# A change to a kernel

A Trainium2 kernel in raw Bass. Each change is traced through the code before it is run; then its result is given, and at the end why.

## The inputs

From the reference program:

~~~python
D_MODEL = 1024
BATCH = 1
SEQ = 512
DEPTH = 2
GRID_W = 64
CTX_LEN = 256
N_EVEN = (DEPTH + 1) // 2
N_ODD = DEPTH // 2
RNN_WIDTH = D_MODEL // 2
LRU_HEADS = 8
LRU_HEAD_DIM = RNN_WIDTH // LRU_HEADS
LRU_CONV = 4
LRU_C = 8.0
LRU_A_MIN = 0.9
LRU_A_MAX = 0.999
HYENA_WIDTH = D_MODEL // 2
HYENA_ORDER = 2
HYENA_SHORT_CONV = 3
FILTER_EMB = 33
FILTER_HIDDEN = 64
HYENA_DECAY_TARGET = 1e-2
HYENA_FAST_PCT = 0.3
HYENA_SLOW_PCT = 1.5
HYENA_SHIFT = 0.05
IN_WIDTH = 2 * RNN_WIDTH + (HYENA_ORDER + 1) * HYENA_WIDTH
CONF_KERNEL = 31
N_EXPERTS = 16
EC_CAPACITY = 2
EXPERT_FF = 1024
N_MOD = 6
EPS = 1e-6
DEPTH_2 = 1
N_MIXERS = 4
MIX_WIDTH = 256
HEAD_DIM = 64
N_HEADS = 4
NORM_EPS = 1e-6
NEG_INF = -1e30
GDN_CONV = 4
GDN_CHUNK = 64
SG_CHUNK = 128
SG_GROUPS = 4
SG_GROUP_DIM = MIX_WIDTH // SG_GROUPS
RWKV_DECAY_RANK = 64
RWKV_A_RANK = 64
RWKV_GN_EPS = 64e-5
RW_WIDTH = 3 * MIX_WIDTH + RWKV_DECAY_RANK + RWKV_A_RANK
NSA_KV_DIM = HEAD_DIM
NSA_CMP_LEN = 32
NSA_SEL_BLOCK = 64
def setup_inputs(seed=0):
    out = dict(first_inputs(seed))
    for name, value in second_inputs(seed + 1).items():
        if name != "x":
            out[name + "_2"] = value
    return out
def setup_inputs(seed=0):
    import zlib
    import numpy as np
    out = dict(_drawn_inputs(seed))
    spreads = {}
    factors = {'conv_a_b': 2.772,
     'lru_br': 51.932,
     'lru_bi': 27.395,
     'conv_b_b': 6.671,
     'filt_freq': 2.904,
     'cf_b1': 8.0,
     'cf_dw_b': 7.293,
     'cf_ln_b': 8.0,
     'cf_b2': 8.0,
     'sg_ln_gain_2': 4.685,
     'sg_ln_bias_2': 32.819,
     'sg_b_s_2': 3.004,
     'rw_w_up_2': 3.293,
     'rw_a0_2': 5.545,
     'rw_k_k_2': 136.26,
     'rw_k_a_2': 3.283,
     'rw_gn_bias_2': 8.0,
     'nsa_cmp_pos_2': 4.99,
     'gdn_norm_2': 2.736,
     'rw_gn_gain_2': 2.978}
    for name, (base, spread) in spreads.items():
        noise = np.random.default_rng([zlib.crc32(name.encode()), seed]).standard_normal(out[name].shape)
        drawn = base * np.exp(spread * noise) if base else spread * noise
        out[name] = jnp.asarray(drawn.astype(out[name].dtype))
    for name, factor in factors.items():
        out[name] = (out[name] * factor).astype(out[name].dtype)
    return out
~~~

## The kernel

This version passes the check below. Parts that the changes do not touch are left out, as marked.

~~~python
import itertools
import math
import numpy as np
import concourse.bass as bass
from concourse import mybir
F32 = mybir.dt.float32
ALU = mybir.AluOpType
ACT = mybir.ActivationFunctionType
AXX = mybir.AxisListType.X
P = 128
T = 512
D = 1024
KD = D // P
# ... lines 14 to 26 left out
GRID_W = 64
# ... lines 28 to 39 left out
VEC = [("norm1_g", 16), ("norm2_g", 16), ("b_mod", 96), ("conv_a_w", 16), ("conv_a_b", 4),
# ... lines 41 to 53 left out
CONST = [("ident", 128), ("ones", 128), ("sign", 128), ("signs", 1), ("blk1", 128), ("i64", 64), ("strict", 64), ("incl", 64),
# ... lines 55 to 63 left out
def shape_constants():
# ... lines 65 to 70 left out
    put("ones", np.ones((P, P)))
# ... lines 72 to 104 left out
def head_constants():
    p, j = np.arange(P)[:, None], np.arange(32)[None, :]
    sums = [(j // 8 == i) * (j % 8 // 4 == p // 64) for i in range(4)]
    rows = [p % 32 == 8 * i + 4 * (np.arange(P)[None, :] // 64) for i in range(4)]
    return np.concatenate(sums + rows + [p // 32 == np.arange(4)[None, :]], 1).astype(np.float32)
# ... lines 110 to 135 left out
class Kernel:
    def __init__(self, nc, a, known):
        self.nc, self.a, self.known, self.counted = nc, a, known, {}
        self.sems, self.count = {}, {}
        sb = lambda name, shape: nc.alloc_sbuf_tensor(name, shape, F32)
# ... lines 141 to 147 left out
        self.MOD = sb("mods", [P, 2, 48, 2])
        self.SM = sb("small", [P, 64])
        self.mrow = sb("mod_rows", [P, 512])
        self.RT = self.mrow[:, :].rearrange("p (i t) -> p i t", t=P)
        self.RS = [self.R, self.SQ[:, 0, :]]
        self.GA = sb("gains", [P, 5, 8])
        self.cs = sb("cond", [P, KD, 32])
        self.LW = sb("lru_state", [P, 2, 4])
        self.SPL = sb("lru_rate", [P, 3, 8])
        self.bank = [nc.alloc_psum_tensor(f"bank{i}", [P, 512], F32) for i in range(8)]
        self.base = -(-nc.sbuf_base // 32) * 32
    def sem(self, name):
        if name not in self.sems:
            self.sems[name] = self.nc.alloc_semaphore(name)
            self.count[name] = 0
        return self.sems[name]
    def up(self, sem, name=None, step=1):
        s = self.sem(sem)
        self.count[sem] += step
        if name is not None:
            assert name not in self.counted, name
            self.counted[name] = (sem, self.count[sem])
        return s, step
    def at(self, name):
        sem, value = self.known[name] if self.known else ("vector", 1)
        return self.sem(sem), value
    def vec(self, ins, name=None):
        ins.then_inc(*self.up("vector", name))
        self.nc.vector.wait_ge(self.sems["vector"], self.count["vector"])
# ... lines 177 to 182 stand in the diff
        return self.nc.tensor.transpose(out, in_, self.con("ident", 0, n, 0, n))
    def here(self, name, engine):
        self.sem(engine)
        self.counted[f"{name}.{engine}"] = (engine, self.count[engine])
    def vector_of(self, name, i=0, n=1, parts=P):
        o = VOFF[name] + i
        return self.V[0:parts, o:o + n]
    def con(self, name, i=0, n=None, p0=0, p1=P):
        o = COFF[name] + i
        return self.C[p0:p1, o:o + (n if n is not None else dict(CONST)[name] - i)]
    def blocks(self, name, i):
        return self.a[name][i].rearrange("p (k c) -> p k c", c=P)
class Place:
    def __init__(self, nc, at):
        self.nc, self.next = nc, at
    def sb(self, name, shape):
        t = self.nc.alloc_sbuf_tensor_at(name, shape, F32, offset=self.next)
        self.next += -(-4 * math.prod(shape[1:]) // 32) * 32
        assert self.next <= self.nc.sbuf_usable_end, name
        return t
    def then(self):
        return Place(self.nc, self.next)
# ... lines 205 to 222 left out
def most_of(filler):
    for n in itertools.count():
# ... lines 225 to 227 left out
def strips_tensor(k, name, c, kd, src, b):
    t = k.nc.tensor
    t.wait_ge(*k.at(f"{name}.sq{c}"))
    for g in range(4):
        ins = k.mm(k.bank[b][32 * g:32 * g + 32, 0:P], k.con("ones", 0, 32), src[:, g * P:(g + 1) * P], c == 0, c == kd - 1)
    ins.then_inc(*k.up("tensor", f"{name}.sum{c}"))
def square_scalar(k, name, c, dst, src, ready, scale=1.0):
    k.nc.scalar.wait_ge(*k.at(ready))
    k.act(k.nc.scalar.activation(dst, src, ACT.Square, scale=scale), f"{name}.sq{c}")
def root_table_scalar(k):
    k.act(k.nc.scalar.activation(k.SM[:, 63:64], k.con("ones", 0, 1), ACT.Sqrt))
# ... lines 239 to 245 left out
def apart_vector(k, name, i=0, rows=None, strip="strip"):
    rows = k.RT[:, i, :] if rows is None else rows
    k.vec(k.nc.vector.tensor_tensor(fm3(k.RS[i][:, :], 4), rows.unsqueeze(1).broadcast_to([P, 4, P]),
                                    k.con(strip).unsqueeze(2).broadcast_to([P, 4, P]), ALU.mult), f"{name}.strips")
# ... lines 250 to 253 left out
def spread_tensor(k, name, b, i=0):
    t = k.nc.tensor
    t.wait_ge(*k.at(f"{name}.strips"))
    k.mm(k.bank[b][:, :], k.con("ones"), k.RS[i][:, :]).then_inc(*k.up("tensor", f"{name}.spread"))
# ... lines 258 to 261 left out
        k.vec(v.scalar_tensor_tensor(out=dst(c), in0=src(c), scalar=k.GA[:, slot, c:c + 1], in1=k.bank[b][:, :],
                                     op0=ALU.mult, op1=ALU.mult), f"{name}.scaled{c}")
def rms_tensor(k, name, kd, n, b=7):
    for c in range(kd):
        k.nc.tensor.wait_ge(*k.at(f"{name}.sq{c}"))
        k.mm(k.bank[b][:, 0:n], k.con("ones"), k.SQ[:, c % 2, 0:n], c == 0, c == kd - 1).then_inc(
            *k.up("tensor", f"{name}.sum{c}"))
        yield
def all_steps(stream):
    for _ in stream:
        pass
def modulate_scalar(k, name, shift, dst):
    for c in range(KD):
        k.nc.scalar.wait_ge(*k.at(f"{name}.scaled{c}"))
        k.act(k.nc.scalar.activation(dst(c), dst(c), ACT.Identity, bias=shift(c)), f"{name}.shifted{c}")
def gain_vector(k, slot, norm, off, layer, scale_chunk, r=0):
    v = k.nc.vector
    k.vec(v.tensor_scalar(k.GA[:, slot, :], k.MOD[:, layer, scale_chunk:scale_chunk + 8, r], 1.0, None, ALU.add))
    k.vec(v.tensor_tensor(k.GA[:, slot, :], k.GA[:, slot, :], k.vector_of(norm, off, 8), ALU.mult))
def project_sync(k, name, sources, free=(None, None)):
    all_steps(project_steps(k, name, sources, free))
# ... lines 283 to 380 left out
    def add(x, y, e, done=None):
# ... lines 382 to 407 left out
def dwconv_vector(k, dst, src, n, wname, w0, stride, ntap, lead, bname=None, b0=0, name=None):
    v, last = k.nc.vector, [j for j in range(ntap) if j != lead][-1]
    bias = None if bname is None else k.vector_of(bname, b0)
    if bias is None:
        k.vec(v.tensor_scalar(dst[:, 0:n], src[:, 0:n], k.vector_of(wname, w0 + lead * stride), None, ALU.mult))
    else:
        k.vec(v.tensor_scalar(dst[:, 0:n], src[:, 0:n], k.vector_of(wname, w0 + lead * stride), bias, ALU.mult, ALU.add))
    for j in range(ntap):
        d = j - lead
        if d:
            lo, hi = max(0, -d), min(n, n - d)
            k.vec(v.scalar_tensor_tensor(out=dst[:, lo:hi], in0=src[:, lo + d:hi + d], scalar=k.vector_of(wname, w0 + j * stride),
                                         in1=dst[:, lo:hi], op0=ALU.mult, op1=ALU.add), name if j == last else None)
# ... lines 421 to 434 left out
        k.vec(v.scalar_tensor_tensor(out=tmp3, in0=tmp3, scalar=1.0 / d, in1=tmp2, op0=ALU.add, op1=ALU.mult))
    k.vec(v.scalar_tensor_tensor(out=tmp, in0=tmp3, scalar=1.0, in1=tmp, op0=ALU.add, op1=ALU.mult))
    k.vec(v.tensor_scalar(x, x, 0.0, None, ALU.max))
    k.vec(v.scalar_tensor_tensor(out=x, in0=tmp, scalar=2.0, in1=x, op0=ALU.mult, op1=ALU.add), f"{name}.softplus")
def softplus_scalar(k, name, x, tmp):
# ... lines 440 to 442 left out
    k.act(s.activation(tmp, tmp, ACT.Exp, scale=-1.0), f"{name}.exp")
ROWS = [(layer, n) for layer in range(2) for n in range(24)]
NEARLY = 4 * KD
def adaln_sync(k, wm, lo, hi, free=()):
    p, slots = k.nc.sync, wm.shape[1]
    for n in range(lo, hi):
        layer, j = ROWS[n]
        if n - slots >= lo:
            p.wait_ge(*k.at(f"ad.row{n - slots}"))
        elif n - lo < len(free):
            p.wait_ge(*k.at(free[n - lo]))
        src = k.a["w_mod"][layer].rearrange("(k p) c -> k p c", p=P)[j % KD][:, (j // KD) * 2048:(j // KD + 1) * 2048]
        p.dma_start(wm[:, (n - lo) % slots, :], src).then_inc(*k.up(f"wm{lo}_{(n - lo) % slots}", f"ad.w{n}", 16))
        yield
def adaln_tensor(k, wm, cs, lo, hi, rows):
    t, slots = k.nc.tensor, wm.shape[1]
    for n in range(lo, hi):
        g, c = n // KD, n % KD
        t.wait_ge(*k.at(f"ad.w{n}"))
        if c == 0 and g >= 2:
            t.wait_ge(*k.at(f"ad.mods{g - 2}"))
        for q in range(4):
            ins = k.mm(k.bank[4 + g % 2][32 * q:32 * q + 32, :], cs[:, c, :], wm[:, (n - lo) % slots, 512 * q:512 * q + 512],
                       c == 0, c == KD - 1)
        ins.then_inc(*k.up("tensor", f"ad.row{n}"))
        if c == 4 and n > lo + KD:
            turned_tensor(k, g - 1, rows)
        yield
    turned_tensor(k, hi // KD - 1, rows)
    yield
def turned_tensor(k, g, rows):
    k.nc.tensor.wait_ge(*k.at("consts"))
    k.nc.tensor.wait_ge(*k.at(f"ad.rows{g}"))
    for j in range(4):
        ins = k.turn(k.bank[4 + g % 2][:, j * P:(j + 1) * P], rows[:, j * P:(j + 1) * P])
    ins.then_inc(*k.up("tensor", f"ad.turned{g}"))
def adaln_vector(k, lo, hi):
    v = k.nc.vector
    for n in range(lo, hi):
        g, c = n // KD, n % KD
        if c == 6 and n > lo + KD:
            mods_vector(k, g - 1)
        if c == KD - 1:
            rows_vector(k, g, k.mrow)
        yield
    mods_vector(k, hi // KD - 1)
    yield
def rows_vector(k, g, rows):
    k.nc.vector.wait_ge(*k.at(f"ad.row{KD * g + KD - 1}"))
    k.vec(k.nc.vector.tensor_copy(rows[:, :], k.bank[4 + g % 2][:, :]), f"ad.rows{g}")
def mods_vector(k, g):
    v, layer, i = k.nc.vector, g // 3, g % 3
    v.wait_ge(*k.at(f"ad.turned{g}"))
    turned = k.bank[4 + g % 2][:, :].rearrange("p (j q r) -> p q j r", q=4, r=32)
    bias = k.vector_of("b_mod", 48 * layer + 16 * i, 16).rearrange("p (q j) -> p q j", q=4)
# ... lines 498 to 503 stand in the diff
class Filters:
    def __init__(self, at):
        self.wm = at.sb("wmod", [P, 3, 2048])
        self.w3 = at.sb("filt_w3", [P, 4, RW])
# ... lines 508 to 517 left out
class Mixer:
    def __init__(self, k):
        at = Place(k.nc, k.base)
        self.kf = at.sb("spectrum", [P, 2, 9, RW])
        self.gw = at.sb("lru_w", [P, 16, P])
        self.filters = Filters(at.then())
        late = at.then()
        self.fw = late.sb("dft", [P, 2, 2 * T])
        self.inv = late.sb("idft", [P, 8, T // 2])
        self.pr = late.sb("proj", [P, 20, T])
        lru = late.then()
        self.slot = lru.sb("lru_slots", [P, 2, 2, 3, T])
        more = lru.then()
# ... lines 531 to 536 stand in the diff
        k.mixed = lru.next
        top = Place(k.nc, (k.nc.sbuf_usable_end - 4 * (KD * TC + TC)) // 32 * 32)
        self.xc = top.sb("ctx", [P, KD, TC])
        self.rc = top.sb("ctx_rms", [P, TC])
        self.ra = k.SQ[:, :, :].rearrange("p s (c t) -> p (s c) t", c=2)
        self.wm = k.X[:, :, :].rearrange("p (s c) t -> p s (c t)", s=2)
# ... lines 543 to 557 left out
def filter_hidden_tensor(k, f, layer):
    t = k.nc.tensor
    t.wait_ge(*k.at(f"sp.w{layer + 1}"))
    if layer:
# ... lines 562 to 566 left out
def zeros_tensor(k, m, count):
    for _ in range(count):
        k.mm(k.bank[7][:, :], m.gw[:, 0, :], m.gw[:, 4:8, :].rearrange("p a b -> p (a b)"))
def opening_tensor(k, m, f, first, second):
    t = k.nc.tensor
    t.wait_ge(*k.at("lru.clear"))
    zeros_tensor(k, m, 1)
    filter_hidden_tensor(k, f, 0)
    t.wait_ge(*k.at("cond"))
# ... lines 576 to 586 left out
    all_steps(rms_tensor(k, "rc", KD, TC, 7))
    next(first)
    all_steps(taps)
    t.wait_ge(*k.at("sp.row0"))
    for c, _ in enumerate(rms_tensor(k, "rx", KD, T, 6)):
# ... lines 592 to 594 left out
    for j, _ in enumerate(bins_tensor(k, f, 0)):
        if j == 1:
            all_steps(first)
        if j in (3, 5, 7, 8):
            next(second)
    for _ in taps_tensor(k, f, 1):
# ... lines 601 to 603 left out
    t, bank = k.nc.tensor, k.bank
# ... lines 605 to 620 left out
def bins_tensor(k, f, o):
    t, bank = k.nc.tensor, k.bank
    t.wait_ge(*k.at(f"sp.parts{o}.1"))
    for j in range(9):
# ... lines 625 to 627 left out
        if j < 8:
# ... lines 629 to 631 left out
            if j < 2:
                ins = k.mm(b[:, :], k.con("sign", 0, P, 0, 1), f.edge[:, :], False, True)
        else:
            for n in range(2):
                k.mm(b[0:1, :], k.con("signs"), f.parts[:, 0, n, :], n == 0, False)
            ins = k.mm(b[0:1, :], k.con("ones", 0, 1, 0, 1), f.edge[:, :], False, True)
        ins.then_inc(*k.up("tensor", f"sp.bins{o}.{j}"))
        yield
def sine_vector(k, ps, layer, dst, name):
    v, f = k.nc.vector, k.vector_of(f"filt_freq{layer}", parts=FHID)
    k.vec(v.tensor_scalar(dst, ps, k.vector_of(f"filt_b{layer + 1}", parts=FHID), f, ALU.add, ALU.mult))
# ... lines 643 to 646 left out
    k.vec(v.scalar_tensor_tensor(out=dst, in0=q, scalar=-c1, in1=dst, op0=ALU.mult, op1=ALU.add))
    k.vec(v.scalar_tensor_tensor(out=dst, in0=q, scalar=-(2 * math.pi - c1), in1=dst, op0=ALU.mult, op1=ALU.add))
    k.vec(v.tensor_scalar(dst, dst, 3.1415925, -3.1415925, ALU.min, ALU.max), name)
def opening_vector(k, m, f):
    v, bank, SPL = k.nc.vector, k.bank, k.SPL
    k.vec(v.memset(k.cs[:, :, :], 0.0), "cond.clear")
    k.vec(v.memset(f.w3[FHID:P, :, :], 0.0), "sp.clear")
    k.vec(v.memset(m.gw[:, :, :], 0.0), "lru.clear")
    k.vec(v.memset(f.hid[FHID:P, 1, :], 0.0))
    k.vec(v.memset(f.hid[FHID:FHID + 1, 1, :], 1.0), "sp.ones")
    v.wait_ge(*k.at("vecs"))
    k.vec(v.tensor_scalar(SPL[:, 0, :], k.vector_of("lru_lam", 0, 8), -1.0, None, ALU.mult), "rate.in")
# ... lines 659 to 675 left out
    all_steps(taps)
    inverse_vector(k, "rc", TC, m.rc)
    mean_vector(k, "rx", KD, T, k.R, 6)
    rows_vector(k, 0, k.mrow)
# ... lines 680 to 687 left out
    all_steps(taps_vector(k, f, 1))
# ... lines 689 to 700 left out
    v, bank, q, parts = k.nc.vector, k.bank, f.q, f.parts
# ... lines 702 to 719 left out
    k.vec(k.nc.vector.scalar_tensor_tensor(out=dst, in0=src, scalar=k.GA[:, slot, c:c + 1], in1=r, op0=ALU.mult, op1=ALU.mult),
          f"{name}.scaled{c}")
def opening_scalar(k, m, f):
# ... lines 723 to 725 left out
    s.wait_ge(*k.at("cond.clear"))
# ... lines 727 to 782 left out
        ins = k.mm(k.bank[b][:, :], k.W[:, n % 2, c, :], k.H[:, c, :], c == 0, c == KD - 1)
# ... lines 784 to 790 left out
        ins = k.mm(k.bank[6][:, 0:TC], k.W[:, n % 2, c, :], m.xc[:, c, :], c == 0, c == KD - 1)
# ... lines 792 to 797 left out
def unit_tensor(k, m, u):
    t, bank = k.nc.tensor, k.bank
    c, n, x, _, _ = unit_of(m, u)
# ... lines 801 to 806 left out
def unit_scalar(k, m, u):
    s, bank = k.nc.scalar, k.bank
# ... lines 809 to 812 left out
    for d in range(2):
        k.act(s.activation(tmp[:, d, :], bank[2 * d][:, 0:n], ACT.Sigmoid, bias=k.vector_of("lru_br", d * KR + c)))
        k.act(s.activation(q[:, d, 1, :], bank[2 * d + 1][:, 0:n], ACT.Sigmoid, bias=k.vector_of("lru_bi", d * KR + c)),
              f"lu{u}.gates" if d else None)
    for d in range(2):
        j = d * KR + c
        k.act(s.activation(q[:, d, 0, :], tmp[:, d, :], ACT.Tanh, scale=k.SPL[:, 1, j:j + 1]))
        k.act(s.activation(tmp[:, d, :], tmp[:, d, :], ACT.Exp, scale=k.SPL[:, 2, j:j + 1]))
    for d in range(2):
        k.act(s.activation(q[:, d, 2, :], q[:, d, 0, :], ACT.Sqrt, scale=-1.0), f"lu{u}.root{d}")
# ... lines 823 to 827 left out
    k.vec(v.scalar_tensor_tensor(out=s, in0=a, scalar=1.0, in1=s, op0=ALU.add, op1=ALU.mult))
    k.vec(v.scalar_tensor_tensor(out=h, in0=a, scalar=1.0, in1=h, op0=ALU.add, op1=ALU.mult))
# ... lines 830 to 846 left out
def hyena_turn_tensor(k, m, o):
    t, bank = k.nc.tensor, k.bank
# ... lines 849 to 855 left out
    ins.then_inc(*k.up("tensor", f"hy{o}.turned"))
def hyena_turn_scalar(k, m, o):
    k.nc.scalar.wait_ge(*k.at(f"hy{o}.turned"))
# ... lines 859 to 862 left out
    t, bank = k.nc.tensor, k.bank
# ... lines 864 to 874 left out
    v, bank, kf, sd = k.nc.vector, k.bank, m.kf, m.sd
# ... lines 876 to 888 left out
    t, bank = k.nc.tensor, k.bank
# ... lines 890 to 897 left out
def hyena_out_vector(k, m, o, c):
    v, z, b = k.nc.vector, m.pr[:, 8 + c, :], k.bank[c]
    front, back = z[:, 0:T // 2], z[:, T - 1:T // 2 - 1:-1]
    bias = k.vector_of("filt_bias", 4 * o + c)
    v.wait_ge(*k.at(f"hy{o}.back{c}"))
    k.vec(v.scalar_tensor_tensor(out=front, in0=front, scalar=bias, in1=b[:, 0:TC], op0=ALU.mult, op1=ALU.add))
    k.vec(v.scalar_tensor_tensor(out=back, in0=back, scalar=bias, in1=b[:, 0:TC], op0=ALU.mult, op1=ALU.add))
# ... lines 905 to 908 left out
    return k.W[:, i, :, :] if i < 2 else m.we[:, :, :]
def out_sync(k, m, experts):
    p = k.nc.sync
    for i in range(KD):
# ... lines 913 to 918 stand in the diff
                unit_sync(k, experts, n)
        p.wait_ge(*k.at(f"in{18 + i}.mm" if i < 2 else "in19.mm" if i == 2 else f"wo.mm{i - 3}"))
        p.dma_start(out_weights(k, m, i % 3), k.blocks("w_out", i)).then_inc(*k.up(f"wo{i % 3}", f"wo.w{i}", 16))
def out_half_tensor(k, m, i, q):
    for c in range(4 * q, 4 * q + 4):
        ins = k.mm(k.bank[4 + i % 4][:, :], out_weights(k, m, i % 3)[:, c, :], m.pr[:, 4 + c, :], c == 0, c == KD - 1)
    return ins
def out_tensor(k, m, experts):
    t = k.nc.tensor
# ... lines 928 to 933 stand in the diff
        if i >= 3:
            t.wait_ge(*k.at(f"wo.w{i}"))
            if i >= 4:
                t.wait_ge(*k.at(f"wo.out{i - 4}"))
# ... lines 938 to 942 left out
def out_vector(k, m, experts):
    v = k.nc.vector
    router_vector(k, experts)
    v.wait_ge(*k.at("x.again"))
    for i in range(KD):
# ... lines 948 to 955 stand in the diff
    rows = adaln_sync(k, m.filters.wm, KD, 2 * KD, [f"ad.row{n}" for n in (6, 7, 5)])
    for _ in range(3):
        next(rows)
    p.wait_ge(*k.at("lru.clear"))
    p.dma_start(m.gw[0:64, :, 0:64], a["lru_w"][0]).then_inc(*k.up("lru_w0", "lru.w0", 16))
    p.dma_start(m.gw[64:128, :, 64:128], a["lru_w"][1]).then_inc(*k.up("lru_w1", "lru.w1", 16))
    block_sync(k, 0)
    block_sync(k, 1)
    all_steps(rows)
    p.wait_ge(*k.at(f"ad.row{2 * KD - 1}"))
    p.dma_start(m.fw[:, :, :], a["dft"].rearrange("p (k t) -> p k t", k=2)).then_inc(*k.up("dft", "hy.dft", 16))
    p.dma_start(m.inv[:, :, :], a["idft"].rearrange("p (k t) -> p k t", k=8)).then_inc(*k.up("idft", "hy.idft", 16))
    rows = adaln_sync(k, m.wm, 2 * KD, NEARLY)
    p.wait_ge(*k.at(f"mx.scaled{KD - 1}"))
    next(rows)
    next(rows)
# ... lines 972 to 980 stand in the diff
def mixer0_tensor(k, m, experts):
    t = k.nc.tensor
    first = adaln_tensor(k, m.filters.wm, k.cs, 0, KD, k.mrow)
    second = adaln_tensor(k, m.filters.wm, k.cs, KD, 2 * KD, k.mrow)
    opening_tensor(k, m, m.filters, first, second)
# ... lines 986 to 992 stand in the diff
        if n == 1:
            all_steps(bins_tensor(k, m.filters, 1))
        if n:
            unit_tensor(k, m, n - 1)
        else:
            all_steps(second)
    for n in range(KR, 16):
# ... lines 1000 to 1018 stand in the diff
def mixer0_vector(k, m, experts):
# ... lines 1020 to 1026 stand in the diff
                      f"cc.conv{n}")
        v.wait_ge(*k.at(f"in{n}.mm"))
        dwconv_vector(k, m.pr[:, KR + n, :], k.bank[7][:, :], T, "conv_a_w", n, KR, 4, 1, "conv_a_b", n, f"cx.conv{n}")
        if n >= 2:
            for d in range(2):
# ... lines 1032 to 1035 left out
    for n in range(KR, 16):
        v.wait_ge(*k.at(f"in{n}.mm"))
        c = n - KR
        dwconv_vector(k, m.pr[:, 8 + c, :], k.bank[6 + n % 2][:, :], T, "conv_b_w", c, 12, 3, 1, "conv_b_b", c, f"in{n}.out")
        if c < KR:
# ... lines 1041 to 1060 stand in the diff
    v.wait_ge(*k.at("consts.more"))
    fence(k, "layer0", "vector")
def gated_vector(k, m, c):
    k.nc.vector.wait_ge(*k.at(f"in{16 + c}.out"))
# ... lines 1065 to 1084 left out
class Experts:
    def __init__(self, k, layer):
        L, at = f"_{layer}", Place(k.nc, k.base)
        self.layer, self.name = layer, f"e{layer}"
# ... lines 1089 to 1096 left out
        self.pt, self.tok = k.R, k.mrow
# ... lines 1098 to 1107 left out
        self.rg = (at if layer else top).sb("router_gain" + L, [P, KD + 1, 32])
# ... lines 1109 to 1112 left out
        assert layer == 0 or late.next <= k.nc.sbuf_usable_end
# ... lines 1114 to 1117 left out
        up = [(i, q, e, j) for i in range(NPAIR) for e in range(2) for j in range(2) for q in (1, 3)]
# ... lines 1119 to 1125 left out
def router_sync(k, m):
    k.nc.sync.dma_start(m.rt[:, :, :], k.a["router"][m.layer].rearrange("p (k e) -> p k e", k=KD)).then_inc(
        *k.up("router", f"{m.name}.router", 16))
def unit_sync(k, m, n, h=None):
    i, q, e, j = m.order[n]
    src, dst = k.a[f"exp_w{q}"][m.layer].rearrange("e j p (k f) -> e j p k f", k=4)[2 * i + e, j], m.ring[n % NRING]
# ... lines 1132 to 1157 left out
def router_vector(k, m):
    v = k.nc.vector
    gain_vector(k, 2, "norm2_g", 8 * m.layer, m.layer, 32)
# ... lines 1161 to 1163 left out
    shift = k.MOD[:, m.layer, 24:24 + KD, 0].unsqueeze(2).broadcast_to([P, KD, NE])
# ... lines 1165 to 1168 left out
def route_sums_tensor(k, m, c, squares):
# ... lines 1170 to 1177 left out
    if c == 0:
        ins = k.mm(b[:, P:P + NE], k.con("ones"), m.sh[:, :], False, True)
    ins.then_inc(*k.up("tensor", f"{m.name}.n.sum{c}"))
def route_tensor(k, m):
    t, bank, name = k.nc.tensor, k.bank, m.name
# ... lines 1183 to 1187 left out
        ins = k.turn(bank[2][0:NE, n * P:(n + 1) * P], m.pb[:, n, :])
# ... lines 1189 to 1205 left out
def route_scalar(k, m):
    s, bank, name = k.nc.scalar, k.bank, m.name
    s.wait_ge(*k.at(f"{name}.mean"))
    k.act(s.activation(m.rs[:, :], m.rs[:, :], ACT.Sqrt), f"{name}.root")
    k.act(s.activation(k.SM[:, 62:63], k.con("ones", 0, 1), ACT.Exp))
    s.wait_ge(*k.at(f"{name}.centred"))
    k.act(s.activation(m.pb[:, :, :], m.pb[:, :, :], ACT.Exp), f"{name}.exp")
    for n in range(NT):
        for h in range(2):
            s.wait_ge(*k.at(f"{name}.h_tm{n}.{h}"))
            k.act(s.activation(m.ht[:, n, 512 * h:512 * h + 512], bank[4 + (2 * n + h) % 4][:, :], ACT.Identity,
                               scale=m.rs[:, n:n + 1]), f"{name}.ht{n}.{h}")
        s.dma_start(k.a[f"rows{m.layer}"][n * P:(n + 1) * P, :], m.ht[:, n, :]).then_inc(*k.up(f"{name}.rows{n}", f"{name}.kept{n}", 16))
def route_vector(k, m):
    v, bank, name, SM = k.nc.vector, k.bank, m.name, k.SM
# ... lines 1221 to 1264 left out
        ins = k.mm(b[:, 0:NE + 1], picked(m, i)[:, n, :, :].rearrange("p e c -> p (e c)"), m.told[:, n, :], n == 0, n == NT - 1)
# ... lines 1266 to 1281 left out
def rows_pool(k, m):
# ... lines 1283 to 1285 left out
    for i in range(NPAIR - NFETCH, NPAIR):
# ... lines 1287 to 1289 left out
        g.indirect_dma_start(rows_of(m, i), None, k.a[f"rows{m.layer}"], bass.IndirectOffsetOnAxis(m.place[:, 0:1], 0)).then_inc(
# ... lines 1291 to 1304 left out
def gather_scalar(k, m, i, h):
    k.nc.scalar.wait_ge(*k.at(f"{m.name}.gather{i}.{h}"))
    for c in range(4 * h, 4 * h + 4):
        k.act(k.nc.scalar.activation(m.xs[:, c, :], k.bank[6 + h][:, (c % 4) * P:(c % 4 + 1) * P], ACT.Identity,
                                     bias=k.MOD[:, m.layer, 24 + c, 0:1], scale=k.GA[:, 2, c:c + 1]),
# ... lines 1310 to 1333 left out
    t, bank = k.nc.tensor, k.bank
    t.wait_ge(*k.at(f"{m.name}.hs{i}.{e}"))
    for c in range(4):
        ins = k.turn(bank[2 + e][:, c * P:(c + 1) * P], m.hs[:, e, c * P:(c + 1) * P])
# ... lines 1338 to 1355 left out
        k.vec(v.scalar_tensor_tensor(out=k.X[:, c, :], in0=k.bank[4 + c % 2][:, :], scalar=k.MOD[:, m.layer, 40 + c, 0:1],
                                     in1=k.X[:, c, :], op0=ALU.mult, op1=ALU.add), f"{m.name}.add{i}.{c}")
# ... lines 1358 to 1372 left out
    t, bank = k.nc.tensor, k.bank
# ... lines 1374 to 1447 left out
        at = Place(k.nc, k.base)
        self.wm = at.sb("cf_wmod", [P, 14, 2048])
# ... lines 1450 to 1452 left out
        self.rows = at.sb("cf_rows", [P, 512])
        self.fast = Pairs(k, Place(k.nc, k.base + 8 * 8192), "c2", ((0, 1), (6, 7)))
def mixer1_sync(k, m, experts):
    rows, slots = adaln_sync(k, m.wm, NEARLY, len(ROWS)), m.wm.shape[1]
    for i, _ in enumerate(project_steps(k, "c1", [k.blocks("cf_w1", c + KD * q) for c in range(KD) for q in range(2)])):
# ... lines 1458 to 1464 left out
    k.nc.sync.wait_ge(*k.at(f"ad.row{NEARLY + 7}"))
# ... lines 1466 to 1468 left out
    k.nc.sync.wait_ge(*k.at(f"ad.row{len(ROWS) - 1}"))
# ... lines 1470 to 1472 left out
    t, bank = k.nc.tensor, k.bank
    spread_tensor(k, "c0", 2)
    rows = adaln_tensor(k, m.wm, k.cs, NEARLY, len(ROWS), m.rows)
# ... lines 1476 to 1479 left out
    for _ in range(KD):
# ... lines 1481 to 1522 left out
def mixer1_vector(k, m, experts):
    v, bank, u, gs = k.nc.vector, k.bank, m.u, m.gs
# ... lines 1525 to 1527 left out
    rows, half = T // GRID_W, (CF_K - 1) // 2
    tap = lambda d, c: k.vector_of("cf_dw_w", (half + d) * KD + c)
    for i in range(KD):
# ... lines 1531 to 1538 left out
        for d in range(-(rows - 1), rows):
            if d:
                lo, hi = max(0, -d * GRID_W), min(T, T - d * GRID_W)
# ... lines 1542 to 1559 left out
    v.wait_ge(*k.at(f"ad.row{len(ROWS) - 1}"))
# ... lines 1561 to 1570 left out
        at = Place(k.nc, k.base)
# ... lines 1572 to 1587 left out
        self.at, self.til, self.qt, self.aq, self.kh = (d.sb("delta_" + n, [P, 4, T]) for n in ("at", "til", "qt", "aq", "kh"))
        self.bv, self.aak, self.ark, self.vv, self.kv = (d.sb("delta_" + n, [P, 2, T]) for n in ("bv", "aak", "ark", "v", "kv"))
        self.lam = d.sb("delta_lam", [P, 4, NCH])
        self.z3, self.up = self.ys[:, 4, :], self.ys[:, 5, 0:256]
# ... lines 1592 to 1610 left out
        self.wm = self.pj[:, 8:12, :].rearrange("p (s k) t -> p s (k t)", s=2).rearrange("p s (k c) -> p s k c", c=P)
# ... lines 1612 to 1694 left out
        rows = m.pj[:, 2 * i:2 * i + 2, :].rearrange("p e t -> p (e t)")
# ... lines 1696 to 1733 left out
        k.vec(v.scalar_tensor_tensor(out=y, in0=lw, scalar=k.vector_of("rw_mu_2", c), in1=y, op0=ALU.mult, op1=ALU.add),
              f"rw.mixed{c}")
# ... lines 1736 to 1772 left out
        self.rows = k.SQ
# ... lines 1774 to 1798 left out
        ins = k.mm(b[:, :], w[:, c, :], k.H[:, c, :], c == 0, c == KD - 1)
# ... lines 1800 to 1839 left out
def open_scalar(k, g, j):
    s, row = k.nc.scalar, g.rows[:, j % 2, :]
# ... lines 1842 to 1845 left out
    s.dma_start(k.a["gates"][j], row).then_inc(*k.up(f"gate{j % 2}", f"gates.stored{j}", 16))
# ... lines 1847 to 1951 left out
def head_sums_tensor(k, name, after, src, b):
    k.nc.tensor.wait_ge(*k.at(after))
    k.mm(k.bank[b][:, :], k.con("blk1"), src).then_inc(*k.up("tensor", name))
# ... lines 1955 to 1959 left out
        ins = k.mm(k.bank[b][32 * g:32 * g + 32, 0:P], m.heads[:, 32 * i:32 * i + 32], src[:, g * P:(g + 1) * P], i == 0, last)
# ... lines 1961 to 1977 left out
def head_square_scalar(k, name, after, dst, src, scale=1.0):
    k.nc.scalar.wait_ge(*k.at(after))
    k.act(k.nc.scalar.activation(dst, src, ACT.Square, scale=scale), name)
# ... lines 1981 to 1983 left out
    k.vec(v.scalar_tensor_tensor(out=x, in0=k.bank[b][:, :], scalar=-1.0 / HD, in1=x, op0=ALU.mult, op1=ALU.add),
          f"{name}.centred{i}")
# ... lines 1986 to 1988 left out
    k.vec(v.scalar_tensor_tensor(out=x, in0=x, scalar=gain, in1=k.bank[b][:, :], op0=ALU.mult, op1=ALU.mult), f"{name}.scaled{i}")
# ... lines 1990 to 1995 left out
def to_rows_tensor(k, name, b, src, dst=HALVES):
# ... lines 1997 to 1999 left out
    ins.then_inc(*k.up("tensor", f"{name}.turned"))
    yield
def to_rows_scalar(k, name, b, dst):
    yield
    k.nc.scalar.wait_ge(*k.at(f"{name}.turned"))
# ... lines 2005 to 2007 left out
def gdn_prepare_tensor(k, m, filler):
    t, bank, PJ, SL = k.nc.tensor, k.bank, m.pj, m.sl
# ... lines 2010 to 2022 left out
    for p in range(2):
# ... lines 2024 to 2026 left out
        k.mm(bank[1][:, :], k.con("selb", p * P, P, 32, 36), SL[32:36, :]).then_inc(*k.up("tensor", f"gp{p}.spread"))
        yield
        yield
        for _ in range(5 - 2 * p):
# ... lines 2031 to 2058 left out
        for _ in range(5 - 2 * p):
# ... lines 2060 to 2065 left out
    v, bank, PJ, SL, SM = k.nc.vector, k.bank, m.pj, m.sl, k.SM
# ... lines 2067 to 2094 left out
        k.vec(v.scalar_tensor_tensor(out=m.til[:, p, :], in0=key, scalar=-1.0, in1=B, op0=ALU.mult, op1=ALU.mult))
# ... lines 2096 to 2103 left out
        k.vec(v.scalar_tensor_tensor(out=E, in0=E, scalar=-1.0, in1=BB, op0=ALU.mult, op1=ALU.mult))
# ... lines 2105 to 2139 left out
    t, bank, PJ = k.nc.tensor, k.bank, m.pj
# ... lines 2141 to 2174 left out
    s, bank, PJ = k.nc.scalar, k.bank, m.pj
# ... lines 2176 to 2195 left out
        k.act(s.activation(L, L, ACT.Exp, scale=-1.0), f"rp{p}.exp2")
# ... lines 2197 to 2201 left out
def rwkv_prepare_vector(k, m):
# ... lines 2203 to 2207 left out
    for p in range(2):
# ... lines 2209 to 2239 left out
        v.wait_ge(*k.at(f"rp{p}.vv.turned"))
# ... lines 2241 to 2316 left out
def levels_tensor(k, m, d):
    t = k.nc.tensor
    for p in range(4):
# ... lines 2320 to 2326 left out
        ins.then_inc(*k.up("tensor", f"lv0.turned{p}"))
# ... lines 2328 to 2353 left out
def levels_vector(k, m, d):
# ... lines 2355 to 2358 left out
    for p in range(4):
        v.wait_ge(*k.at(f"lv0.turned{p}"))
# ... lines 2361 to 2446 left out
def spatial_tensor(k, m, filler):
# ... lines 2448 to 2461 left out
    for n in range(NT):
# ... lines 2463 to 2466 left out
        ins.then_inc(*k.up("tensor", f"sp.turned{n}"))
# ... lines 2468 to 2501 left out
def spatial_vector(k, m):
# ... lines 2503 to 2511 left out
    for n in range(NT):
        v.wait_ge(*k.at(f"sp.turned{n}"))
# ... lines 2514 to 2521 left out
UNITS = [(n // 2, n % 2, 2 * (n % 3)) for n in range(2 * NT)]
FIRST = ((0, 2), (1, 5))
NBANKS = (1, 2, 5, 6)
def keys_tensor(k, m):
# ... lines 2526 to 2533 left out
    ins.then_inc(*k.up("tensor", "ky.turned"))
# ... lines 2535 to 2563 left out
def keys_vector(k, m):
# ... lines 2565 to 2574 left out
    v.wait_ge(*k.at("ky.turned"))
# ... lines 2576 to 2606 left out
def scores_tensor(k, m, n):
    t, bank = k.nc.tensor, k.bank
    c, hp, _ = UNITS[n]
    n1, n2, _ = blocks_of(m, c)
# ... lines 2611 to 2618 left out
    for e, r in enumerate(HALVES):
        _, b, o = score_banks(k, n, e)
# ... lines 2621 to 2624 left out
def turned_weights_tensor(k, m, n):
# ... lines 2626 to 2630 left out
    for e in range(2):
        for j, (o, w, _) in enumerate(blocks_of(m, c)[2]):
            ins = k.turn(bank[4 + 2 * e + j // 4][0:w, (j % 4) * P:(j % 4 + 1) * P], m.sc[:, u + e, o:o + w])
        ins.then_inc(*k.up("tensor", f"at{n}.turned{e}"))
# ... lines 2635 to 2726 left out
def turned_weights_scalar(k, m, n):
# ... lines 2728 to 2730 left out
    for e in range(2):
        bb, pt = (k.bank[4 + 2 * e], k.bank[5 + 2 * e]), m.pt[:, e, :]
        s.wait_ge(*k.at(f"at{n}.turned{e}"))
# ... lines 2734 to 2750 left out
def merge_sync(k, m):
# ... lines 2752 to 2754 left out
    for c in range(KD):
        if c >= 2:
            p.wait_ge(*k.at(f"mg.y{c - 2}.3"))
        p.dma_start(m.wm[:, c % 2, :, :], k.blocks("w_branch", c)).then_inc(*k.up(f"merge_w{c % 2}", f"mg.w{c}", 16))
# ... lines 2759 to 2775 left out
def merge_vector(k, m):
    v = k.nc.vector
    for c in range(KD):
        row, sg = m.mix[:, c, :], m.sg[:, c % 2, :, :]
# ... lines 2780 to 2788 left out
def second_sync(k, m):
# ... lines 2790 to 2796 left out
    all_steps(pairs_sync(k, m.fast, "w3", [k.blocks("w_out_2", i) for i in range(KD)], (last, last)))
# ... lines 2798 to 2862 left out
def two_weights_vector(k, e):
    v, g = k.nc.vector, k.SM[:, 16:24]
    k.vec(v.tensor_tensor(k.GA[:, 3, :], k.vector_of("final_g", 0, 8), k.vector_of("norm_gain_2", 0, 8), ALU.mult))
    k.vec(v.tensor_tensor(g, k.vector_of("final_g", 0, 8), k.vector_of("final_g", 0, 8), ALU.mult))
# ... lines 2867 to 2878 left out
def two_norms_vector(k):
    v, bank, r = k.nc.vector, k.bank, k.RT[:, 0, :]
    v.wait_ge(*k.at(f"n1.sum{KD - 1}"))
    k.vec(v.tensor_scalar(r, bank[3][:, 0:P], 1.0 / D, k.con("eps16"), ALU.mult, ALU.add), "n1.mean")
# ... lines 2883 to 2890 left out
def small_vector(k, m):
# ... lines 2892 to 2895 left out
    for c in range(KD):
        k.vec(v.scalar_tensor_tensor(out=k.X[:, c, :], in0=k.X[:, c, :], scalar=k.vector_of("final_g", c), in1=bank[4][:, :],
                                     op0=ALU.mult, op1=ALU.mult))
def second_vector(k, m):
# ... lines 2900 to 2910 left out
    for _ in range(4 * EARLY):
# ... lines 2912 to 2926 left out
    for c in range(KD):
        k.vec(v.scalar_tensor_tensor(out=k.X[:, c, :], in0=k.X[:, c, :], scalar=k.vector_of("final_gain_2", c), in1=bank[2][:, :],
                                     op0=ALU.mult, op1=ALU.mult), f"n3.out{c}")
def build(nc, a, known):
    k = Kernel(nc, a, known)
    nc.sync.dma_start(k.V[:, :], a["vecs"]).then_inc(*k.up("vecs", "vecs", 16))
    mixer0, experts0, mixer1, experts1, second = Mixer(k), Experts(k, 0), Conformer(k), Experts(k, 1), Second(k)
    mixer0_vector(k, mixer0, experts0)
# ... lines 2935 to 2938 left out
    mixer0_scalar(k, mixer0)
# ... lines 2940 to 2943 left out
    mixer0_tensor(k, mixer0, experts0)
# ... lines 2945 to 2947 left out
    experts_tensor(k, experts0, first_sums)
    mixer1_tensor(k, mixer1, experts1)
    def both_sums(c):
        for i in (c - 2,) if 2 <= c < KD - 1 else (KD - 3, KD - 2, KD - 1) if c == KD - 1 else ():
# ... lines 2952 to 2957 stand in the diff
    mixer0_sync(k, mixer0, experts0)
    fence(k, "layer0", "sync")
    experts_sync(k, experts0, NEARLIER)
    fence(k, experts0.name, "sync")
# ... lines 2962 to 3027 left out
def program(make, shapes):
    known, nc = {}, None
    for _ in range(2):
# ... lines 3031 to 3033 left out
        for layer in range(2):
            a[f"rows{layer}"] = nc.dram_tensor(f"token_rows{layer}", (T, D), F32, kind="Internal").ap()
# ... lines 3036 to 3048 left out
~~~

## The check

Each version is built for the chip and then run in the instruction-level simulator with its race detector on. The run must end, and the outputs must be finite and agree with the reference within bounds. A version can fail by a data race, a semaphore race, a deadlock, NaN or inf, wrong values, a read of memory that it has not written, or a refusal by the build. The simulator fills memory that was never written with NaN and refuses most reads of bytes that still belong to an earlier tile. The race detector takes semaphore waits and drains, with what follows from them, as order. Queue order serves between TensorE's matmuls and transposes, except in the row-tile case below; on another engine it does not order a compute instruction's write after an earlier compute instruction's read, whatever the distance. It also counts as data races, when nothing orders them, two engines on one PSUM bank and 32-partition quadrant, reads included; two matmuls from different row tiles of one tiling mode into one bank and quadrant; and two Pool instructions in which different Q7 cores both read or both write the same 16 partitions, the cores being counted from each operand's start partition. A wait on an engine's compute instruction covers its earlier compute instructions. Most reads of SBUF or PSUM bytes last written under another tensor's name are refused, padding included.

## Change 1, to the kernel above

~~~diff
--- before.py
+++ after.py
@@ -177,6 +177,9 @@
     def act(self, ins, name=None):
         ins.then_inc(*self.up("scalar", name))
         self.nc.scalar.wait_ge(self.sems["scalar"], self.count["scalar"])
+    def pool(self, ins, name=None):
+        ins.then_inc(*self.up("pool", name))
+        self.nc.gpsimd.wait_ge(self.sems["pool"], self.count["pool"])
     def mm(self, out, lhsT, rhs, start=True, stop=True):
         return self.nc.tensor.matmul(out, lhsT, rhs, start=start, stop=stop, skip_group_check=True)
     def turn(self, out, in_, n=P):
@@ -498,6 +501,35 @@
     for r in range(2):
         o = k.MOD[:, layer, 16 * i:16 * i + 16, r].rearrange("p (q j) -> p q j", q=4)
         k.vec(v.tensor_tensor(o, turned[:, :, :, r], bias, ALU.add), f"ad.mods{g}" if r else None)
+def summed_pool(k, m, lo, hi):
+    p = k.nc.gpsimd
+    for n in range(lo, hi):
+        g, c = n // KD, n % KD
+        w, scale = m.wm[:, (n - lo) % 2, :], k.cs[:, c, 0:1]
+        p.wait_ge(*k.at(f"ad.w{n}"))
+        if c == 0:
+            p.wait_ge(*k.at(f"ad.sums{g - 1}" if n > lo else "cond"))
+            k.pool(p.tensor_scalar(m.acc[:, :], w, scale, None, ALU.mult), f"ad.row{n}")
+        else:
+            k.pool(p.tensor_scalar(w, w, scale, None, ALU.mult))
+            k.pool(p.tensor_tensor(m.acc[:, :], m.acc[:, :], w, ALU.add), f"ad.row{n}")
+def sums_tensor(k, m, g):
+    t = k.nc.tensor
+    t.wait_ge(*k.at(f"ad.row{KD * g + KD - 1}"))
+    t.wait_ge(*k.at(f"ad.mods{g - 2}"))
+    for q in range(4):
+        ins = k.mm(k.bank[4 + g % 2][32 * q:32 * q + 32, :], k.con("ones", 0, 32), m.acc[:, 512 * q:512 * q + 512])
+    ins.then_inc(*k.up("tensor", f"ad.sums{g}"))
+def sums_vector(k, g, rows):
+    k.nc.vector.wait_ge(*k.at(f"ad.sums{g}"))
+    k.vec(k.nc.vector.tensor_copy(rows[:, :], k.bank[4 + g % 2][:, :]), f"ad.rows{g}")
+def gain_mods_vector(k, g):
+    v, layer, i = k.nc.vector, g // 3, g % 3
+    v.wait_ge(*k.at(f"ad.turned{g}"))
+    turned = k.bank[4 + g % 2][:, :].rearrange("p (j q r) -> p q j r", q=4, r=32)
+    bias = k.vector_of("b_mod", 48 * layer + 16 * i, 16).rearrange("p (q j) -> p q j", q=4)
+    o = k.MOD[:, layer, 16 * i:16 * i + 16, 0].rearrange("p (q j) -> p q j", q=4)
+    k.vec(v.tensor_tensor(o, turned[:, :, :, 0], bias, ALU.add), f"ad.mods{g}")
 def steps_of(n):
     for _ in range(n):
         yield
@@ -531,6 +563,7 @@
         self.tmp = lru.sb("lru_tmp", [P, 2, 2, T])
         self.we = lru.sb("w_more", [P, KD, P])
         hy = late.then()
+        self.acc = lru.then().sb("mod_sums", [P, 2048])
         self.sd = hy.sb("z_spectrum", [P, 2, NT, RW])
         self.zt = hy.sb("z_tm", [P, 4, RW])
         self.xz = [self.pr[:, 0:KR, :].rearrange("p c (q t) -> p c q t", q=2), more.sb("z_halves", [P, KR, 2, T // 2])]
@@ -913,6 +946,7 @@
         if i == 3:
             p.wait_ge(*k.at("cc3.mm"))
             router_sync(k, experts)
+            p.wait_ge(*k.at(f"ad.sums{NEARLY // KD - 1}"))
             unit_sync(k, experts, 0)
             p.wait_ge(*k.at(f"hy1.product{NT - 1}"))
             for n in range(1, NEARLIER):
@@ -928,6 +962,7 @@
     for i in range(3):
         t.wait_ge(*k.at(f"wo.w{i}"))
         t.wait_ge(*k.at("ya3"))
+        t.wait_ge(*k.at("ad.mods3"))
         out_half_tensor(k, m, i, 0)
     t.wait_ge(*k.at(f"hy1.out{KR - 1}"))
     for i in range(KD):
@@ -948,8 +983,7 @@
         v.wait_ge(*k.at(f"wo.mm{i}"))
         k.vec(v.scalar_tensor_tensor(out=k.X[:, i, :], in0=k.bank[4 + i % 4][:, :], scalar=k.MOD[:, 0, 16 + i, 0:1],
                                      in1=k.X[:, i, :], op0=ALU.mult, op1=ALU.add), f"wo.out{i}")
-ROWS_BEHIND = (5, 7, 9, 11, 13, 14, 15)
-ROWS_WITH = {7: 1, 9: 1, 11: 1, 13: 1, 15: 1, 16: 1, 17: 2, 18: 1}
+ROWS_WITH = range(4, 18)
 def mixer0_sync(k, m, experts):
     p, a = k.nc.sync, k.a
     all_steps(adaln_sync(k, m.filters.wm, 0, KD))
@@ -972,9 +1006,8 @@
     p.dma_start(k.C[:, NFIRST:], a["consts"][:, NFIRST:]).then_inc(*k.up("consts_more", "consts.more", 16))
     for n in range(2, 20):
         block_sync(k, n)
-        for _ in range(ROWS_WITH.get(n, 0)):
+        if n in ROWS_WITH:
             next(rows)
-    all_steps(rows)
     p.wait_ge(*k.at(f"ad.row{NEARLY - 1}"))
     p.dma_start(k.X[:, :, :], a["x_fm"].rearrange("p (k t) -> p k t", k=KD)).then_inc(*k.up("x_in", "x.again", 16))
     out_sync(k, m, experts)
@@ -986,7 +1019,6 @@
     t.wait_ge(*k.at(f"mx.shifted{KD - 1}"))
     t.wait_ge(*k.at("lru.w0"))
     t.wait_ge(*k.at("lru.w1"))
-    rows = adaln_tensor(k, m.wm, k.cs, 2 * KD, NEARLY, k.mrow)
     for n in range(KR):
         ctx_block_tensor(k, m, n)
         block_tensor(k, n, 7, f"cx.conv{n - 1}" if n else "sp.row1")
@@ -1000,19 +1032,20 @@
         block_tensor(k, n, 6 + n % 2, f"in{n - 2}.out" if n >= 6 else "cc.conv3" if n == 4 else "cx.conv3")
         if n in UNIT_AFTER:
             unit_tensor(k, m, UNIT_AFTER[n])
-        if n in ROWS_BEHIND:
-            next(rows)
+        if n == 13:
+            sums_tensor(k, m, 2)
     for o in range(2):
         hyena_turn_tensor(k, m, o)
-        next(rows, None)
+        if o == 0:
+            turned_tensor(k, 2, k.mrow)
         block_tensor(k, 16 + 2 * o, 6, f"in{14 + 2 * o}.out")
-        next(rows, None)
+        if o:
+            sums_tensor(k, m, 3)
         hyena_bins_tensor(k, m, o)
-        next(rows, None)
         block_tensor(k, 17 + 2 * o, 7, f"in{15 + 2 * o}.out")
-        next(rows, None)
+        if o:
+            turned_tensor(k, 3, k.mrow)
         hyena_back_tensor(k, m, o)
-        next(rows, None)
     out_tensor(k, m, experts)
     t.wait_ge(*k.at("consts.more"))
     fence(k, "layer0", "tensor")
@@ -1020,7 +1053,6 @@
     v = k.nc.vector
     opening_vector(k, m, m.filters)
     rows_vector(k, 1, k.mrow)
-    rows = adaln_vector(k, 2 * KD, NEARLY)
     for n in range(KR):
         v.wait_ge(*k.at(f"cc{n}.mm"))
         dwconv_vector(k, m.ra[:, n, :], k.bank[6][:, 0:TC], TC, "conv_a_w", n, KR, 4, 1, "conv_a_b", n,
@@ -1041,20 +1073,18 @@
             folded_vector(k, m, 0, c)
         for u, d in chains.get(n, ()):
             unit_vector(k, m, u, d)
-        if n in ROWS_BEHIND:
-            next(rows)
-    next(rows)
-    next(rows)
+        if n == 14:
+            sums_vector(k, 2, k.mrow)
+    gain_mods_vector(k, 2)
     hyena_products_vector(k, m, 0)
-    next(rows)
-    next(rows)
     for c in range(KR):
         hyena_out_vector(k, m, 0, c)
         folded_vector(k, m, 1, c)
     hyena_products_vector(k, m, 1)
-    all_steps(rows)
+    sums_vector(k, 3, k.mrow)
     for c in range(KR):
         gated_vector(k, m, c)
+    gain_mods_vector(k, 3)
     for c in range(KR):
         hyena_out_vector(k, m, 1, c)
     out_vector(k, m, experts)
@@ -2952,6 +2982,7 @@
             two_sums_tensor(k, experts1, i)
     experts_tensor(k, experts1, both_sums)
     second_tensor(k, second)
+    summed_pool(k, mixer0, 2 * KD, NEARLY)
     for m in (experts0, experts1):
         rows_pool(k, m)
     p, out = nc.sync, a["out"].rearrange("p (k t) -> p k t", k=KD)
~~~

### Trace

1. The hunks in order.
- `pool()`: semaphore "pool", each instruction followed by a Pool wait on its own count.
- New functions. `summed_pool` touches `m.wm` (a view of `k.X`), `k.cs` and `m.acc`. `sums_tensor` touches banks 4 and 5. `sums_vector` touches `mrow`. `gain_mods_vector` touches `k.MOD` column r=0.
- `self.acc`: [P, 2048] F32, 8192 bytes, placed after `w_more`; `k.mixed` does not include it.
- `out_sync`: waits for `ad.sums3` before `unit_sync(k, experts, 0)`.
- `out_tensor`: waits for `ad.mods3`.
- `ROWS_BEHIND` removed, `ROWS_WITH = range(4, 18)`; `mixer0_sync` takes one row per listed block and the trailing `all_steps(rows)` goes.
- `mixer0_tensor`: `sums_tensor(2)` at n == 13, then `turned_tensor(2)`, `sums_tensor(3)` and `turned_tensor(3)` in the Hyena part.
- `mixer0_vector`: `sums_vector(2)` at n == 14, then `gain_mods_vector(2)`, `sums_vector(3)`, `gain_mods_vector(3)`.
- `build`: `summed_pool(k, mixer0, 16, 32)` before `rows_pool`.

2. Operands on Pool. `tensor_scalar(w, w, scale, None, ALU.mult)` and `tensor_tensor(m.acc, m.acc, w, ALU.add)` use SBUF only, 128 partitions each, with `scale = k.cs[:, c, 0:1]` as a [P, 1] operand. No PSUM is touched, as the Trainium skill's GPSIMD page requires. All operands start at partition 0, so each Q7 core keeps to its own 16 partitions, and `pool()` waits after each instruction. This closes.

3. Is the arithmetic the same for r=0? The old matmul gave row 32q+r = sum over p and c of `cs[p,c,r] * wm[p, 512q+j]`. The new one sums over c in `acc` and over p with `k.con("ones", 0, 32)`, so each of the 32 rows of strip q holds the r=0 sum. After four 128-column turns, `turned[:, :, :, 0]` picks column j*128+32q. The value is right. Only r=0 is written for groups 2 and 3. The printed readers of MOD chunks 32 to 47 of layer 0 use index 0 (`k.MOD[:, m.layer, 40 + c, 0:1]`, `gain_vector` with r=0). The readers of layer 1 chunks 0 to 15 are left out.

4. Are the bytes of `acc` initialised? At n=16, c=0, so `tensor_scalar(m.acc[:, :], w, scale, ...)` writes all 2048 columns before any add reads them. At n=24 it overwrites them, after `ad.sums2` shows that the matmuls of group 2 have read them. `cs` is ready through "cond". This closes.

5. Is a slot of `wm` reused safely? `wm` has two slots: `rearrange("p (s c) t -> p s (c t)", s=2)`. The DMA of row n waits for `ad.row{n-2}`, now a Pool count taken at the last instruction that reads the slot. Each Pool scaling also waited for `ad.w{n}`. This is ordered. The reload of X waits for `ad.row31`, the final Pool instruction of this part. It also closes.

6. How many rows does sync issue? Two calls of `next(rows)` before the block loop issue rows 16 and 17. The blocks n=4..17 issue 14 more: n=4 issues row 18, n=5 row 19, and in general block n issues row n+14; n=17 issues row 31. That gives 16 rows, so dropping `all_steps(rows)` loses none.

7. Where may each of these rows be issued? In `adaln_sync`, `if n - slots >= lo: p.wait_ge(*k.at(f"ad.row{n - slots}"))`, with slots=2 and lo=16.
- n=4: row 18 waits for `ad.row16`, which needs only `ad.w16` and "cond".
- n=9: row 23 waits for `ad.row21`, on Pool after `ad.w21`.
- n=10: row 24 waits for `ad.row22`. Fine.
- n=11: row 25 waits for `ad.row23`. Fine.
- n=12: row 26 waits for `ad.row24`.

8. What does `ad.row24` need? In `summed_pool` n=24 gives g=3, c=0, so `p.wait_ge(*k.at(f"ad.sums{g - 1}" if n > lo else "cond"))` is a wait for `ad.sums2`. The accumulator must have been read by TensorE. The increment comes from `ins.then_inc(*k.up("tensor", f"ad.sums{g}"))` in `sums_tensor(k, m, 2)`.

9. When does TensorE reach it? In `for n in range(KR, 16)` the order is `block_tensor(k, n, 6 + n % 2, ...)`, then a possible unit, then `if n == 13: sums_tensor(k, m, 2)`. So the whole of block 13 stands ahead of it in TensorE's program.

10. What does block 13 need? Its matmuls read `k.W[:, n % 2, c, :]`, slot 1, which has to hold the weights of block 13. The body of `block_sync` is left out, but its calls number 0, 1 and then `range(2, 20)`, one for each of the 20 blocks, and `W` is indexed by n % 2. Block 13's weights can therefore only come from `block_sync(k, 13)`: slot 1 still carries block 11 before it.

11. Where is `block_sync(k, 13)` in sync's program? The loop is `block_sync(k, n)` and then `if n in ROWS_WITH: next(rows)`. At n=12 sync issues the weights of block 12, then enters `next(rows)` for row 26 and stops at `wait_ge` on `ad.row24`. `block_sync(k, 13)` is the next trip. The DMA page of the Trainium skill places semaphore waits on the issuing sequencer, so nothing behind this wait is issued.

12. The cycle: sync (row 26) waits for Pool's `ad.row24`; Pool waits for TensorE's `ad.sums2`; TensorE is at block 13, waiting for weights that sync issues only after row 26. Could a threshold let one through early? `ad.sums2` is a value of the "tensor" semaphore that includes its own increment and all earlier ones on that queue, block 13's among them, so it cannot be met without block 13. `ad.row24` is the count on "pool" after the row 24 multiply: rows 16 to 23 give 1+7*2=15 increments and row 24 the 16th, which Pool issues only after its wait. No printed line increments these otherwise.

13. Did the old order avoid it? Before, `ad.row24` was a TensorE matmul issued in the block loop or the Hyena part, `ROWS_WITH` was sparse, and no accumulator had to be drained between groups. The new hand-back through `sums_tensor` at n == 13 came with the denser row schedule, and the two conflict by one block.

14. Remaining places. `sums_tensor(2)` waits for `ad.mods0`, long done; bank 4 is then free of group 0. `sums_tensor(3)` waits for `ad.mods1`, likewise. `mrow` is overwritten for group 3 by `sums_vector(3)`, with `gain_mods_vector(2)` earlier on Vector having waited for `ad.turned2`, so its readers are done. `out_tensor` uses banks 4 to 7 and waits for `ad.mods3` first. `acc` against the expert ring is guarded by `ad.sums3`. Whether `acc` reaches the context tile `xc` at the top of SBUF depends on the sizes of V and C, whose lists are left out; the total cannot be formed.

15. Weighing. The cycle of step 12 holds on every schedule. The possible overlap of `acc` with `ctx` is unproved. The arithmetic, slot reuse and operand legality close. The forecast is a deadlock with sync at row 26, Pool at row 24 and TensorE at block 13.

Verdict before the run: it deadlocks (chance of passing: 4 in 100).

### Result

The version deadlocked.

~~~text
DeadlockException: Deadlock detected!
simulate(): machine quiescent with 9 timeline(s) still parked — deadlock:
  Core 0: SP waits for PL, PL waits for PE, PE waits for SP.
  Core 0: SP is stuck at I-14589 (DMACopy, kernel.py:458): pool (Sem161) is 15 and must be >= 16. PL I-14438 (TensorScalarPtr, kernel.py:512) would add 1, but PL is stuck at it; 14 more instructions would add to it.
  Core 0: PL is stuck at I-14438 (TensorScalarPtr, kernel.py:512): tensor (Sem102) is 83 and must be >= 85. PE I-6938 (Matmult, kernel.py:184) would add 1, but comes 8 instructions after I-6930, where PE is stuck; 869 more instructions would add to it.
  Core 0: PE is stuck at I-6930 (EventSemaphore, just before kernel.py:184): w1 (Sem160) is 96 and must be >= 112. SP I-14591 (DMACopy, kernel.py:809) would add 16, but comes 1 instruction after I-14589, where SP is stuck; 20 more instructions would add to it.
  Core 0: DVE is stuck at I-769 (TensorScalarPtr, kernel.py:417): tensor (Sem102) is 83 and must be >= 84. PE I-6938 (Matmult, kernel.py:184) would add 1, but comes 8 instructions after I-6930, where PE is stuck; 869 more instructions would add to it.
  Core 0: ACT is stuck at I-4690 (EventSemaphore, just before kernel.py:894): tensor (Sem102) is 83 and must be >= 88. PE I-6938 (Matmult, kernel.py:184) would add 1, but comes 8 instructions after I-6930, where PE is stuck; 
~~~

## Trying a fix

Step 12 names it: pool is 15 and must be >= 16 for row 26; tensor is 83 and must be >= 85 for `ad.sums2`; w1 is 96 and must be >= 112 for block 13. DVE lacks 84; the ACT line is cut. Step 14's possible `acc` overlap also needs order.

~~~diff
--- before.py
+++ after.py
@@ -509,5 +509,5 @@
         p.wait_ge(*k.at(f"ad.w{n}"))
         if c == 0:
-            p.wait_ge(*k.at(f"ad.sums{g - 1}" if n > lo else "cond"))
+            p.wait_ge(*k.at(f"ad.sums{g - 1}" if n > lo else "cc3.mm"))
             k.pool(p.tensor_scalar(m.acc[:, :], w, scale, None, ALU.mult), f"ad.row{n}")
         else:
@@ -1033,5 +1033,5 @@
         if n in UNIT_AFTER:
             unit_tensor(k, m, UNIT_AFTER[n])
-        if n == 13:
+        if n == 12:
             sums_tensor(k, m, 2)
     for o in range(2):
~~~

Block 12's weights precede row 26 on sync, and `ad.sums2` needs only rows up to 23, issued with block 9, so the cycle opens. `cc3.mm` follows TensorE's wait for "cond" and orders `acc` after the context reads; its weights precede row 18, so this wait should close no cycle. Sixteen rows remain, and no space is added. Left-out readers of `MOD` with r=1 or of the context tile are the main remaining risk. Chance of passing: 83 in 100.

The patched version passed the check.

The pass confirms that `sums_tensor(k, m, 2)` at n == 12 breaks the cycle; the patched version was not run on a chip. It cures the fault, but the `cc3.mm` hunk, not tested alone, rests on left-out sizes. It adds order that no run shows to be needed and gives up Pool's overlap with the context blocks. `ad.sums2` does not need "only rows up to 23": `t.wait_ge(*k.at(f"ad.mods{g - 2}"))` and block 12 also precede it.

## Why change 1 failed

The deciding rule comes from the code and the message: each engine meets its waits in program order, so the read that frees `m.acc` may not stand behind weights that sync issues after a row waiting for that read. The DMA page of the Trainium skill adds that a DMA's wait sits on the issuing sequencer. Before the change the old `ROWS_WITH` put row 26 behind block 18. A chip should hang on the same three waits (not run).

The trace in hindsight. The trace's forecast was right, and the cause too. Steps 8 to 12 decided it, and their counts hold. Step 10 rested on the left-out body of `block_sync`; the message bears it out. Step 14's doubt whether `acc` reaches `ctx` rested on left-out sizes. The patched version keeps `acc` where it is but makes its first write wait for `cc3.mm`, so its pass does not settle that doubt. The deadlocked run, whose TensorE had passed the context matmuls, reported no refused read. Step 14's remark that `ad.sums3` guards `acc` against the expert ring also leaned on unprinted placement.

To carry over. When a single accumulator replaces PSUM groups, find which DMA first waits on the next group. Check that neither the instruction draining the old group nor anything ahead of it on its engine needs something that is issued behind that DMA by the same engine.
